# A change to a kernel

A Trainium2 kernel in Tile. Each change is traced through the code before it is run; then its result is given, and at the end why.

## The inputs

From the reference program:

~~~python
D_MODEL = 2048
BATCH = 1
SEQ = 256
DEPTH = 1
D_MIX = D_MODEL
DA_WIDTH = D_MIX // 2
DA_HEADS = 8
DA_HEAD_V = DA_WIDTH // DA_HEADS
DA_HEAD_QK = DA_HEAD_V // 2
GLA_WIDTH = D_MIX - DA_WIDTH
GLA_HEADS = 4
GLA_KEY_DIM = GLA_WIDTH // 2
GLA_HEAD_K = GLA_KEY_DIM // GLA_HEADS
GLA_HEAD_V = GLA_WIDTH // GLA_HEADS
GLA_GATE_RANK = 16
GLA_GATE_NORMALIZER = 16.0
GLA_CHUNK = 64
Q_BLOCK = 128
D_FF = ((8 * D_MODEL // 3 + 255) // 256) * 256
CONV_WIDTH = 3
NORM_EPS = 1e-6
N_MOD = 6
PROJ_SIZES = (DA_WIDTH, DA_WIDTH, DA_WIDTH,
              GLA_KEY_DIM, GLA_KEY_DIM, GLA_WIDTH,
              GLA_WIDTH, GLA_GATE_RANK)
N_PROJ = sum(PROJ_SIZES)
PROJ_SPLITS = tuple(int(s) for s in np.cumsum(PROJ_SIZES)[:-1])
kernel_name = "hybrid_diffattn_gla_convffn_adaln"
_drawn_inputs = setup_inputs
def setup_inputs(seed: int = 0) -> dict:
    key = jax.random.key(seed)
    ks = jax.random.split(key, 20)
    n = jax.random.normal
    f = jnp.float32
    return {
        "x": n(ks[0], (BATCH, SEQ, D_MODEL), f),
        "c": n(ks[1], (BATCH, D_MODEL), f),
        "w_ada": n(ks[2], (DEPTH, D_MODEL, N_MOD * D_MODEL), f) * D_MODEL ** -0.5,
        "b_ada": n(ks[3], (DEPTH, N_MOD * D_MODEL), f) * 0.02,
        "g_mix_norm": 1.0 + 0.02 * n(ks[4], (DEPTH, D_MODEL), f),
        "w_in": n(ks[5], (DEPTH, D_MODEL, N_PROJ), f) * D_MODEL ** -0.5,
        "diff_lambda": 0.1 * n(ks[6], (DEPTH, 4, DA_HEAD_QK), f),
        "g_diff_subln": 1.0 + 0.02 * n(ks[7], (DEPTH, DA_HEAD_V), f),
        "w_gk_up": n(ks[8], (DEPTH, GLA_GATE_RANK, GLA_KEY_DIM), f) * GLA_GATE_RANK ** -0.5,
        "b_gk": 0.02 * n(ks[9], (DEPTH, GLA_KEY_DIM), f),
        "g_gla_norm": 1.0 + 0.02 * n(ks[10], (DEPTH, GLA_HEAD_V), f),
        "w_o": n(ks[11], (DEPTH, D_MIX, D_MODEL), f) * D_MIX ** -0.5,
        "g_ffn_norm": 1.0 + 0.02 * n(ks[12], (DEPTH, D_MODEL), f),
        "w_up": n(ks[13], (DEPTH, D_MODEL, 2 * D_FF), f) * D_MODEL ** -0.5,
        "w_conv": n(ks[14], (DEPTH, CONV_WIDTH, D_FF), f) * CONV_WIDTH ** -0.5,
        "b_conv": 0.02 * n(ks[15], (DEPTH, D_FF), f),
        "w_down": n(ks[16], (DEPTH, D_FF, D_MODEL), f) * D_FF ** -0.5,
        "g_final": 1.0 + 0.02 * n(ks[17], (D_MODEL,), f),
    }
def setup_inputs(seed=0):
    import zlib
    import numpy as np
    out = dict(_drawn_inputs(seed))
    spreads = {}
    factors = {'g_mix_norm': 4.398,
     'g_diff_subln': 62.624,
     'b_gk': 23.42,
     'g_gla_norm': 31.189,
     'g_ffn_norm': 13.275,
     'b_conv': 21.309,
     'g_final': 23.784}
    for name, (base, spread) in spreads.items():
        noise = np.random.default_rng([zlib.crc32(name.encode()), seed]).standard_normal(out[name].shape)
        drawn = base * np.exp(spread * noise) if base else spread * noise
        out[name] = __import__('jax').numpy.asarray(drawn.astype(out[name].dtype))
    for name, factor in factors.items():
        out[name] = (out[name] * factor).astype(out[name].dtype)
    return out
~~~

## The kernel

This version passes the check below. Parts that the changes do not touch are left out, as marked.

~~~python
import math
from contextlib import ExitStack
import concourse.bass as bass
from concourse import mybir
from concourse._compat import with_exitstack
F32 = mybir.dt.float32
F32R = mybir.dt.float32r
BF16 = mybir.dt.bfloat16
U8 = mybir.dt.uint8
AF = mybir.ActivationFunctionType
ALU = mybir.AluOpType
AX = mybir.AxisListType
P = 128
T = 256
NTB = T // P
D = 2048
KT = D // P
KGROUPS = (2, 4, 4, 6)
DA_HEADS = 8
GLA_HEADS = 4
D_FF = 5632
NCH = D_FF // 512
FT = D_FF // P
EPS = 1e-6
DA_SCALE = 64 ** -0.5
GLA_SCALE = 128 ** -0.5
LAM_INIT = 0.8 - 0.6 * math.exp(-0.3 * 0)
NLEV = 7
R_K, R_LAST, R_LATER, R_WO, R_SP, R_UP = 1.2, 1.0, 0.3, 0.3, 1.05, 0.25
F_GLA, F_DA0, F_DA1 = 2.2, 1.5, 1.6
TAIL_O = 2
TAIL_D = 2
ADA1 = (2, 2, 2, 2, 2, 2, 2, 2)
UGROUPS = (4, 4, 8)
NSP = 7
NK = 9
FIRST_PE = (1, 3, 15)
C_DQ, C_DK, C_DV, C_GQ, C_GK, C_GV, C_GG, C_LOW = 0, 1024, 2048, 3072, 3584, 4096, 5120, 6144
@with_exitstack
def tile_decoder_layer(
    ctx: ExitStack, tc, x, c, w_ada, b_ada, g_mix_norm, w_in, diff_lambda, g_diff_subln,
    w_gk_up, b_gk, g_gla_norm, w_o, g_ffn_norm, w_up, w_conv, b_conv, w_down, g_final, out,
):
    nc = tc.nc
    PSUM = bass.MemoryType.PSUM
    V, A, G, PE = nc.vector, nc.scalar, nc.gpsimd, nc.tensor
    const = ctx.enter_context(tc.tile_pool(name="const", bufs=1))
    xpool = ctx.enter_context(tc.tile_pool(name="xpool", bufs=1))
    accp = ctx.enter_context(tc.tile_pool(name="accp", bufs=2))
    stage = ctx.enter_context(tc.tile_pool(name="stage", bufs=1))
    ktp = ctx.enter_context(tc.tile_pool(name="ktp", bufs=8))
    RAW, WH, WL = 5, 3, 3
    w_ada_v = w_ada[0].rearrange("(kt p) n -> p kt n", p=P)
    w_in_v = w_in[0].rearrange("(kt p) n -> p kt n", p=P)
    w_o_v = w_o[0].rearrange("(kt p) n -> p kt n", p=P)
    w_up_v = w_up[0].rearrange("(kt p) n -> p kt n", p=P)
    w_down_v = w_down[0].rearrange("(kt p) n -> p kt n", p=P)
    def kt_tile(name):
        return ktp.tile([P, 2, 2, T], F32R, tag="kt", name=name)
    bg, credit, rate = [], [0.0], [0.0]
    fg, fcredit, frate = [], [0.0], [0.0]
    def fstep():
        while fg:
            if next(fg[0], "end") != "end":
                return
            fg.pop(0)
    def fdrain():
        while fg:
            fstep()
    def step():
        while bg:
            if next(bg[0][1], "end") != "end":
                return
            bg.pop(0)
    def drain(name):
        while any(n == name for n, _ in bg):
            step()
    def load_unit(view, kt, c0):
        credit[0] += rate[0]
        while credit[0] >= 1.0:
            credit[0] -= 1.0
            step()
        fcredit[0] = fcredit[0] + frate[0] if fg else 0.0
        while fcredit[0] >= 1.0:
            fcredit[0] -= 1.0
            fstep()
        raw = stage.tile([P, 2, 512], F32, tag="raw", name="raw", bufs=RAW)
        nc.sync.dma_start(out=raw, in_=view[:, kt:kt + 2, c0:c0 + 512])
        h = stage.tile([P, 2, 512], F32R, tag="wh", name="wh", bufs=WH)
        l = stage.tile([P, 2, 512], F32R, tag="wl", name="wl", bufs=WL)
        A.activation(h, raw, AF.Copy)
        V.tensor_tensor(l, raw, h, op=ALU.subtract)
        return h, l
    def b_block(ps, view, c0, kts, xt, first, last, done=None, tail=0):
        units = kts[::2]
        rest = None
        groups = [[kt] for kt in units[:len(units) - tail]] + ([units[-tail:]] if tail else [])
        for gi, group in enumerate(groups):
            ws = [(kt, *load_unit(view, kt, c0)) for kt in group]
            seq = [(kt, h, l, j, m) for kt, h, l in ws for j in range(2) for m in range(4)]
            if len(group) > 1:
                seq.sort(key=lambda x: x[4] // 2)
            for kt, h, l, j, m in seq:
                k = kt + j
                ms = slice(m * P, (m + 1) * P)
                for i, (w, xx) in enumerate(((h, 0), (h, 1), (l, 0))):
                    PE.matmul(
                        ps[:, m * T:(m + 1) * T], w[:, j, ms], xt[k][:, xx, :],
                        start=(first and k == kts[0] and m % 2 == 0 and i == 0),
                        stop=(last and k == kts[-1] and m % 2 == 1 and i == 2),
                        skip_group_check=True,
                    )
                if rest:
                    rest = (rest[0] - 1, rest[1])
                    if rest[0] == 0:
                        rest[1]()
                        rest = None
                if done and k == kts[-1] and m % 2:
                    done(m - 1)
                    after = done(m)
                    if rest:
                        rest[1]()
                    rest = (4, after) if after else None
            if rest and group is groups[-1]:
                rest[1]()
    def a_block(ps, view, c0, kts, xt, first, last, tbs=(0, 1)):
        for kt in kts[::2]:
            h, l = load_unit(view, kt, c0)
            for j in range(2):
                k = kt + j
                for tb in tbs:
                    tsl = slice(tb * P, (tb + 1) * P)
                    for i, (w, xx) in enumerate(((h, 0), (l, 0), (h, 1))):
                        PE.matmul(
                            ps[:, tb * 512:(tb + 1) * 512], xt[k][:, xx, tsl], w[:, j, :],
                            start=(first and k == kts[0] and i == 0),
                            stop=(last and k == kts[-1] and i == 2),
                            skip_group_check=True,
                        )
    ident = const.tile([P, P], F32, name="ident")
    G.memset(ident, 0.0)
    G.affine_select(out=ident, in_=ident, compare_op=ALU.not_equal, fill=1.0, base=0,
                    pattern=[[-1, P]], channel_multiplier=1)
    ones = const.tile([P, P], F32, name="ones")
    V.memset(ones, 1.0)
    EPSN = {P: 0, T: 1, D: 2}
    epsn = const.tile([P, 3], F32, name="epsn")
    for n, i in EPSN.items():
        V.memset(epsn[:, i:i + 1], n * EPS)
    def exp_ln_tables():
        tc.keep_in_program_order(A.preload_act_table_set("natural_log_exp_and_others"))
    def rsqrt_m2(dst, src, n, t):
        A.activation(dst, src, AF.Ln, bias=epsn[:, EPSN[n]:EPSN[n] + 1])
        A.activation(dst, dst, AF.Exp, scale=-0.5)
        V.tensor_tensor(t, dst, dst, op=ALU.mult)
        V.scalar_tensor_tensor(t, src, n * EPS, t, op0=ALU.add, op1=ALU.mult)
        V.scalar_tensor_tensor(dst, t, -3.0, dst, op0=ALU.add, op1=ALU.mult)
    vecs = [c[0], g_mix_norm[0], g_ffn_norm[0]]
    cols = const.tile([P, 3 * KT], F32, name="cols")
    bcol = const.tile([P, 6 * KT], F32, name="bcol")
    nconv = const.tile([P, 4, FT], F32, name="nconv")
    xT = xpool.tile([P, KT, T], F32, name="xT")
    s2 = const.tile([P, KT], F32, name="s2")
    sh2 = const.tile([P, KT], F32, name="sh2")
    gt1 = const.tile([P, KT], F32, name="gt1")
    gt2 = const.tile([P, KT], F32, name="gt2")
    w_ada4 = w_ada_v.rearrange("p kt (s n) -> p kt s n", n=D)
    CK, GM, GF = 0, KT, 2 * KT
    def ada_gen(segs, width, c0, finish, psp, on_pe=()):
        n = width * len(segs)
        per = 1024 // n
        acc = accp.tile([P, n], F32, tag="acc", name="acc")
        ps, began = None, False
        n_end = sum(k in on_pe for k in (KT - 2, KT - 1)) // 2 * 2
        if on_pe:
            ps = psp().tile([P, 512], F32, tag="ms", name="ps_mod")
        def columns(src, col):
            for i in range(n // P):
                PE.matmul(ps[:, i:i + 1], src[:, i * P:(i + 1) * P], col, start=(not began and i == 0),
                          stop=False, skip_group_check=True)
        for kt in range(0, KT, per):
            raw = stage.tile([P, per, n], F32, tag="raw", name="raw_a", bufs=RAW)
            rv = raw.rearrange("p k (s n) -> p k s n", n=width)
            if per == 1:
                nc.sync.dma_start(out=rv[:, 0], in_=w_ada4[:, kt, segs[0]:segs[-1] + 1, c0:c0 + width])
            else:
                for i, sg in enumerate(segs):
                    nc.sync.dma_start(
                        out=rv[:, :, i], in_=w_ada4[:, kt:kt + per, sg, c0:c0 + width])
            for j in range(per):
                col = cols[:, CK + kt + j:CK + kt + j + 1]
                if kt + j in on_pe:
                    columns(raw[:, j], col)
                    began = True
                elif kt + j == 0:
                    A.activation(acc, raw[:, j], AF.Copy, scale=col)
                else:
                    V.scalar_tensor_tensor(acc, raw[:, j], col, acc, op0=ALU.mult, op1=ALU.add)
            if kt + per == KT - n_end or kt + per == KT and not n_end:
                if not on_pe:
                    ps = psp().tile([P, 512], F32, tag="ms", name="ps_mod")
                columns(acc, ones[:, 0:1])
            yield
        finish(ps)
        yield
    def mod_cols(s_out, sh_out, seg, g_off, k0, n):
        def finish(ps):
            a, b = k0, k0 + n
            V.tensor_tensor(sh_out[:, a:b], ps[:, 0:n], bcol[:, seg * KT + a:seg * KT + b], op=ALU.add)
            V.tensor_tensor(s_out[:, a:b], ps[:, n:2 * n],
                            bcol[:, (seg + 1) * KT + a:(seg + 1) * KT + b], op=ALU.add)
            V.scalar_tensor_tensor(s_out[:, a:b], s_out[:, a:b], 1.0, cols[:, g_off + a:g_off + b],
                                   op0=ALU.add, op1=ALU.mult)
        return finish
    def gate_cols(dst, seg, hf):
        def finish(ps):
            V.tensor_tensor(dst[:, hf * 8:(hf + 1) * 8], ps[:, 0:8],
                            bcol[:, seg * KT + hf * 8:seg * KT + (hf + 1) * 8], op=ALU.add)
        return finish
    def norm_T(tmp, rst, s_col, sh_col, k0, name, gran):
        res = kt_tile(name)
        val = tmp.tile([P, 2, T], F32, tag="xv", name="xv", bufs=2)
        for j in range(0, 2, gran):
            js = slice(j, j + gran)
            V.tensor_tensor(val[:, js], xT[:, k0 + j:k0 + j + gran],
                            rst.unsqueeze(1).to_broadcast([P, gran, T]), op=ALU.mult)
            for i in range(j, j + gran):
                k = k0 + i
                if gran == 1:
                    A.activation(res[:, 0, i], val[:, i], AF.Identity, scale=s_col[:, k:k + 1],
                                 bias=sh_col[:, k:k + 1])
                A.activation(val[:, i], val[:, i], AF.Identity, scale=s_col[:, k:k + 1], bias=sh_col[:, k:k + 1])
            if gran > 1:
                A.activation(res[:, 0, js], val[:, js], AF.Copy)
            V.tensor_tensor(res[:, 1, js], val[:, js], res[:, 0, js], op=ALU.subtract)
        return [res[:, :, i] for i in range(2)]
    p1 = ExitStack()
    c1 = p1.enter_context(tc.tile_pool(name="c1", bufs=1))
    prj = p1.enter_context(tc.tile_pool(name="prj", bufs=1))
    t1 = p1.enter_context(tc.tile_pool(name="t1", bufs=1))
    psm = p1.enter_context(tc.tile_pool(name="psm", bufs=2, space=PSUM))
    pss = p1.enter_context(tc.tile_pool(name="pss", bufs=4, space=PSUM))
    tc.keep_in_program_order(A.preload_act_table_set("silu_and_others"))
    colst = t1.tile([3 * KT, P], F32, tag="w4", name="colst", bufs=3)
    bst = t1.tile([6 * KT, P], F32, tag="w4", name="bst", bufs=3)
    for i, v in enumerate(vecs):
        (nc.sync, nc.scalar, nc.scalar)[i].dma_start(
            out=colst[i * KT:(i + 1) * KT], in_=v.rearrange("(r p) -> r p", p=P))
    nc.scalar.dma_start(out=bst, in_=b_ada[0].rearrange("(r p) -> r p", p=P))
    ps = pss.tile([P, 512], F32, tag="ms", name="ps_cols")
    PE.transpose(ps[:, 0:3 * KT], colst, ident[0:3 * KT, 0:3 * KT])
    V.tensor_copy(cols, ps[:, 0:3 * KT])
    A.activation(cols[:, CK:CK + KT], cols[:, CK:CK + KT], AF.Silu)
    exp_ln_tables()
    V.tensor_scalar(cols[:, GM:GM + 2 * KT], cols[:, GM:GM + 2 * KT], -0.5 * math.sqrt(D), None, op0=ALU.mult)
    ps = pss.tile([P, 512], F32, tag="ms", name="ps_bcol")
    PE.transpose(ps[:, 0:6 * KT], bst, ident[0:6 * KT, 0:6 * KT])
    A.activation(bcol, ps[:, 0:6 * KT], AF.Copy)
    xtok = [[ktp.tile([P, D // 2], F32, tag="kt", name=f"xtok{tb}{hf}") for hf in range(2)] for tb in range(NTB)]
    for tb in range(NTB):
        for hf in range(2):
            nc.scalar.dma_start(out=xtok[tb][hf], in_=x[0, tb * P:(tb + 1) * P, hf * 1024:(hf + 1) * 1024])
    s1 = c1.tile([P, KT], F32, name="s1")
    sh1 = c1.tile([P, KT], F32, name="sh1")
    causal = c1.tile([P, NTB, T], BF16, name="causal")
    wlow2 = c1.tile([P, KT, 32], F32R, name="wlow2")
    gdiff = c1.tile([P, P], F32, name="gdiff")
    ggla = c1.tile([P, T], F32, name="ggla")
    lam2 = c1.tile([P, 2], F32, name="lam2")
    neglam = c1.tile([P, 1], F32, name="neglam")
    identh = c1.tile([P, DA_HEADS, P], BF16, name="identh")
    cmat = c1.tile([P, NLEV + 2, P], F32R, name="cmat")
    masks = c1.tile([P, NLEV, P], U8, name="masks")
    lowT = c1.tile([64, T], F32, name="lowT")
    def setup_consts():
        dlam = t1.tile([P, 6, 64], F32, tag="w4", name="dlam", bufs=3)
        dl2 = dlam[:, 4:6]
        wlow = t1.tile([P, KT, 16], F32, tag="w4", name="wlow", bufs=3)
        cz = t1.tile([P, NTB, T], F32, tag="w4", name="cz", bufs=3)
# ... lines 280 to 289 left out
        V.tensor_reduce(lam2, dl2, axis=AX.X, op=ALU.add)
# ... lines 291 to 293 left out
        for tb in range(NTB):
# ... lines 295 to 301 left out
        for l in range(NLEV + 2):
            cf = t1.tile([P, P], F32, tag="w4", name="cf", bufs=3)
# ... lines 304 to 324 left out
        for l in range(NLEV):
            h = 1 << l
            nb = P // (2 * h)
            mf = t1.tile([P, P], F32, tag="w4", name="mf", bufs=3)
# ... lines 329 to 336 left out
    BLOCKS = [
# ... lines 338 to 342 left out
    BLOCKS, LATER = BLOCKS[:NK], BLOCKS[NK:]
    pj = {n: prj.tile([P, 1024], F32, name=f"pj_{n}") for n, _, _ in BLOCKS}
    def silu_gates():
        for hp in range(2):
            A.activation(pj[f"gg{hp}"], pj[f"gg{hp}"], AF.Silu)
        exp_ln_tables()
        for hp in range(2):
            gv = pj[f"gg{hp}"].rearrange("p (a b) -> p a b", b=T)
            V.tensor_tensor(gv, gv, ggla.unsqueeze(1).to_broadcast([P, 4, T]), op=ALU.mult)
    lsh = c1.tile([P, NTB, 512], F32R, name="lsh")
    lsl = c1.tile([P, NTB, 512], F32R, name="lsl")
    def log_decay():
        wgk = t1.tile([64, 512], F32, tag="w4", name="wgk", bufs=3)
# ... lines 356 to 359 left out
        for tb in range(NTB):
            ps = pss.tile([P, 512], F32, tag="ms", name="ps_z")
            PE.matmul(ps, lowT[:, tb * P:(tb + 1) * P], wgk, start=True, stop=True)
            e = t1.tile([P, 512], F32, tag="w4", name="lse", bufs=3)
            m = t1.tile([P, 512], F32, tag="w4", name="lsm", bufs=3)
# ... lines 365 to 371 left out
    def finish_T(ps, dst, xi):
        n = ps.shape[1] // T
        pv = ps.rearrange("p (n t) -> p n t", t=T)
        A.activation(dst[:, 0, xi:xi + n], pv, AF.Copy)
        V.tensor_tensor(dst[:, 1, xi:xi + n], pv, dst[:, 0, xi:xi + n], op=ALU.subtract)
    Ws, gates_ready = {}, []
    def gla_a(hd):
        hp, hh = hd // 2, hd % 2
        if hd % 2 == 0:
            W = [t1.tile([P, 4, NTB, P], F32, tag=f"W{i}", name=f"W{i}") for i in range(2)]
        else:
            W = [prj.tile([P, 4, NTB, P], F32, tag=f"pj_{n}", name=f"W_{n}") for n in ("dk1", "dv1")]
        hsl = slice(hd * P, (hd + 1) * P)
        for tb in range(NTB):
            for half in range(2):
                ps = pss.tile([P, 512], F32, tag="ms", name="ps_e")
# ... lines 388 to 407 left out
        for tb, src in ((0, kv), (1, qv)):
# ... lines 409 to 411 left out
    def gla_b(hd):
        W = Ws[hd]
# ... lines 414 to 416 left out
        at = t1.tile([P, 3, P], F32, tag="at", name="at", bufs=2)
        a01 = at[:, 0:2]
        for e in range(0, NLEV + 1, 2):
            ps = pss.tile([P, 512], F32, tag="ms", name="ps_a")
# ... lines 421 to 434 left out
        pc = pss.tile([P, 512], F32, tag="ms", name="ps_c")
# ... lines 436 to 438 left out
        po = pss.tile([P, 512], F32, tag="ms", name="ps_o")
# ... lines 440 to 444 left out
        ss, rr, rt = (t1.tile([P, NTB], F32, tag=f"ogs{i}", name=f"ogs{i}", bufs=2) for i in range(3))
        sq = t1.tile([P, T], F32, tag="ogq", name="ogq", bufs=2)
        for tb in range(NTB):
# ... lines 448 to 453 left out
        for tb in range(NTB):
# ... lines 455 to 457 left out
    def gla_T(hd):
        hp, hh = hd // 2, hd % 2
        mixT[4 + hd] = kt_tile(f"mixT{4 + hd}")
        pt = pss.tile([P, 512], F32, tag="ms", name="ps_t")
        for i in range(2):
            for tb in range(NTB):
                c0 = tb * 512 + hh * T + i * P
                PE.transpose(pt[:, i * T + tb * P:i * T + (tb + 1) * P], pj[f"gg{hp}"][:, c0:c0 + P], ident)
        finish_T(pt, mixT[4 + hd], 0)
    da_st = {}
    def da_a(h):
        b, hb = h // 4, h % 4
        q, k = pj[f"dq{b}"], pj[f"dk{b}"]
        st = t1.tile([P, NTB, 8], F32, tag="st", name="st", bufs=3)
        pt = prj.tile([P, NTB, 2, T], F32, tag=("pj_gv0", "pj_gv1")[h % 2], name="pt")
        ps = [pss.tile([P, 512], F32, tag="ms", name=f"ps_s{m}") for m in range(2)]
# ... lines 474 to 492 left out
    def da_b(h):
# ... lines 494 to 496 left out
        pd_ps = pss.tile([P, 512], F32, tag="ms", name="ps_pd")
        V.reciprocal(st[:, :, 4:6], st[:, :, 2:4])
        V.scalar_tensor_tensor(st[:, :, 6:7], st[:, :, 5:6], neglam[:, 0:1], st[:, :, 2:3],
                               op0=ALU.mult, op1=ALU.mult)
        for tb in range(NTB):
            n = (tb + 1) * P
            V.scalar_tensor_tensor(ptile[:, tb, 0, 0:n], ptile[:, tb, 1, 0:n], st[:, tb, 6:7],
                                   ptile[:, tb, 0, 0:n], op0=ALU.mult, op1=ALU.add)
        for i, (tb, kb) in enumerate(((0, 0), (1, 0), (1, 1))):
            PE.transpose(pd_ps[:, i * P:(i + 1) * P], ptile[:, tb, 0, kb * P:(kb + 1) * P], ident)
        pdT = t1.tile([P, 3, P], F32, tag="at", name="pdT", bufs=2)
        A.activation(pdT, pd_ps[:, 0:384].rearrange("p (a b) -> p a b", b=P), AF.Copy)
        yield
        po = pss.tile([P, 512], F32, tag="ms", name="ps_od")
        v0, v1 = (v[:, tb * 512 + hb * P:tb * 512 + (hb + 1) * P] for tb in range(2))
        PE.matmul(po[:, 0:P], pdT[:, 0], v0, start=True, stop=True, skip_group_check=True)
        PE.matmul(po[:, P:2 * P], pdT[:, 1], v0, start=False, stop=False, skip_group_check=True)
        PE.matmul(po[:, P:2 * P], pdT[:, 2], v1, start=False, stop=True, skip_group_check=True)
        yield
        o = pj[f"dq{b}"][:, hb * T:(hb + 1) * T].rearrange("p (t n) -> p t n", t=NTB)
        sq = t1.tile([P, P], F32, tag="odr", name="odq", bufs=1)
        ss, rr, rt = (t1.tile([P, NTB], F32, tag=f"ods{i}", name=f"ods{i}", bufs=2) for i in range(3))
        for tb in range(NTB):
            A.activation(sq, po[:, tb * P:(tb + 1) * P], AF.Square, scale=st[:, tb, 4:5],
                         accum_out=ss[:, tb:tb + 1])
        rsqrt_m2(rr, ss, P, rt)
        V.tensor_tensor(rr, rr, st[:, :, 4], op=ALU.mult)
        for tb in range(NTB):
            V.scalar_tensor_tensor(o[:, tb], po[:, tb * P:(tb + 1) * P], rr[:, tb:tb + 1], gdiff,
                                   op0=ALU.mult, op1=ALU.mult)
        yield
    def da_T(hp):
        b, hb = hp // 2, hp % 2 * 2
        mixT[hp] = kt_tile(f"mixT{hp}")
        pt = pss.tile([P, 512], F32, tag="ms", name="ps_ot")
        for i in range(2):
            for tb in range(NTB):
                c0 = (hb + i) * T + tb * P
                PE.transpose(pt[:, i * T + tb * P:i * T + (tb + 1) * P], pj[f"dq{b}"][:, c0:c0 + P], ident)
        finish_T(pt, mixT[hp], 0)
    psp = [pss]
    def get_ps():
        return psp[0]
    KG = [list(range(sum(KGROUPS[:g]), sum(KGROUPS[:g + 1]))) for g in range(len(KGROUPS))]
    ada1 = {}
    for g, n in enumerate(ADA1):
        k0 = sum(ADA1[:g])
        ada1.update({k: f"ada1_{g}" for k in range(k0, k0 + n)})
        bg.append((f"ada1_{g}", ada_gen((0, 1), n * P, k0 * P, mod_cols(s1, sh1, 0, GM, k0, n), get_ps,
                                        FIRST_PE if g == 0 else ())))
    for hf in range(2):
        bg.append(("gt1", ada_gen((2,), 1024, hf * 1024, gate_cols(gt1, 2, hf), get_ps)))
    for g in range(4):
        bg.append((f"ada2_{g}", ada_gen((3, 4), 512, g * 512, mod_cols(s2, sh2, 3, GF, 4 * g, 4), get_ps)))
    for hf in range(2):
        bg.append(("gt2", ada_gen((5,), 1024, hf * 1024, gate_cols(gt2, 5, hf), get_ps)))
    def steps(n):
        for _ in range(n):
            step()
    mixT = [None] * (KT // 2)
    def both(*gens):
        gens = list(gens)
        while gens:
            for g in list(gens):
                if next(g, "end") == "end":
                    gens.remove(g)
                else:
                    yield
    def gla():
        for hd in range(GLA_HEADS + 1):
            yield from both(*([gla_b(hd - 1)] if hd else []), *([gla_a(hd)] if hd < GLA_HEADS else []))
    def da(b):
        hs = list(range(4 * b, 4 * b + 4))
        for i in range(5):
            yield from both(*([da_b(hs[i - 1])] if i else []), *([da_a(hs[i])] if i < 4 else []))
            if b and i and i % 2 == 0:
                da_T(hs[i - 1] // 2)
                yield
    hT = []
    def need(kts):
        while len(hT) <= kts[-1]:
            k = len(hT)
            drain(ada1[k])
            hT.extend(norm_T(t1, rst1, s1, sh1, k, f"hT{k}", 1 if k == 0 else 2))
    def in_block(bi, ps, kts, first, last):
        n, c0, tr = BLOCKS[bi]
        need(kts)
        (b_block if tr else a_block)(ps, w_in_v, c0, kts, hT, first, last)
        if bi != 1:
            return
        if kts[0] == 0:
            setup_consts()
        pl = pss.tile([P, 512], F32, tag="ms", name="ps_low")
        for k in kts:
            for xx in range(2):
                PE.matmul(pl[0:32, 0:T], wlow2[:, k, :], hT[k][:, xx, :],
                          start=(k == kts[0] and xx == 0), stop=(k == kts[-1] and xx == 1))
        if kts[0] == 0:
            A.activation(lowT[0:32], pl[0:32, 0:T], AF.Copy)
        else:
            V.tensor_tensor(lowT[0:32], pl[0:32, 0:T], lowT[0:32], op=ALU.add)
    steps(5)
    rst1 = c1.tile([P, T], F32, name="rst1")
    rst2 = const.tile([P, T], F32, name="rst2")
    ps_r = pss.tile([P, 512], F32, tag="ms", name="ps_r")
    for tb in range(NTB):
        sq = t1.tile([P, D // 2], F32, tag="w4", name="sq", bufs=3)
        sqa = c1.tile([P, 4], F32, name="sqa", bufs=2)
        for hf in range(2):
            tc.keep_in_program_order(
                A.activation(sq, xtok[tb][hf], AF.Square, accum_out=sqa[:, hf:hf + 1]))
        V.tensor_tensor(sqa[:, 0:1], sqa[:, 0:1], sqa[:, 1:2], op=ALU.add)
        rsqrt_m2(sqa[:, 2:3], sqa[:, 0:1], D, sqa[:, 3:4])
        dg = t1.tile([P, P], F32, tag="w4", name="dg", bufs=3)
# ... lines 611 to 613 left out
    for k in range(0, KT, 2):
        ps = pss.tile([P, 512], F32, tag="ms", name="ps_xT")
# ... lines 616 to 621 left out
    for g, kts in enumerate(KG):
        last = g == len(KG) - 1
        rate[0] = R_LAST if last else R_K
        def open_block(bi):
            ps = psm.tile([P, 1024], F32, tag="mm", name="ps_mm")
            if g:
                A.activation(ps, pj[BLOCKS[bi][0]], AF.Copy)
            return ps
# ... lines 630 to 654 left out
    rate[0] = R_LATER
    for n, c0, tr in LATER:
# ... lines 657 to 660 left out
        pj[n] = prj.tile([P, 1024], F32, tag=f"pj_{n}", name=f"pj_{n}")
        ps = psm.tile([P, 1024], F32, tag="mm", name="ps_mm")
# ... lines 663 to 672 left out
    KO = list(range(8, 16)) + list(range(0, 8))
    sqs = t1.tile([P, T], F32, tag="odq", name="sqs", bufs=1)
    ps_q = pss.tile([P, 512], F32, tag="ms", name="ps_q")
    def wo_part(nb, ps, a, b):
        mix = [mixT[k // 2][:, :, k % 2] if mixT[k // 2] is not None else None for k in range(KT)]
        def done(m):
            k = nb * 4 + m
            V.scalar_tensor_tensor(xT[:, k], ps[:, m * T:(m + 1) * T], gt1[:, k:k + 1], xT[:, k],
                                   op0=ALU.mult, op1=ALU.add)
            if k == 0:
                A.activation(sqs, xT[:, k], AF.Square)
                return
            sq = t1.tile([P, T], F32, tag="ogq", name="sq2", bufs=2)
            A.activation(sq, xT[:, k], AF.Square)
            if k < KT - 2:
                V.tensor_tensor(sqs, sq, sqs, op=ALU.add)
            if k == KT - 3:
                PE.matmul(ps_q[:, 0:T], ones, sqs, start=True, stop=False)
            if k >= KT - 2:
                PE.matmul(ps_q[:, 0:T], ones, sq, start=False, stop=(k == KT - 1))
        b_block(ps, w_o_v, nb * 512, KO[a:b], mix, a == 0, b == KT, done if b == KT else None,
                TAIL_O if nb == 3 else 0)
    rate[0] = R_WO
    po = [psm.tile([P, 1024], F32, tag="mm", name="ps_o") for _ in range(2)]
    for a, b in ((0, 8), (8, 12), (12, 16)):
        if b == KT:
            fdrain()
        for nb in range(2):
            wo_part(nb, po[nb], a, b)
    for j in range(4):
        cst = t1.tile([FT, P], F32, tag="w4", name="cst", bufs=3)
        src = w_conv[0, j] if j < 3 else b_conv[0]
        nc.scalar.dma_start(out=cst, in_=src.rearrange("(r p) -> r p", p=P))
        ps = pss.tile([P, 512], F32, tag="ms", name="ps_cv")
        PE.transpose(ps[:, 0:FT], cst, ident[0:FT, 0:FT])
        A.activation(nconv[:, j], ps[:, 0:FT], AF.Copy)
    for nb in range(2, 4):
        wo_part(nb, psm.tile([P, 1024], F32, tag="mm", name="ps_o"), 0, KT)
    rate[0] = 0.0
    drain("ada2_0")
    rt2 = t1.tile([P, T], F32, tag="ogq", name="rt2", bufs=2)
    rsqrt_m2(rst2, ps_q[:, 0:T], D, rt2)
    h2T = []
    def need2(tmp, kts):
        while len(h2T) <= kts[-1]:
            k = len(h2T)
            drain(f"ada2_{k // 4}")
            h2T.extend(norm_T(tmp, rst2, s2, sh2, k, f"h2T{k}", 1 if k == 0 else 2))
    UG = [list(range(sum(UGROUPS[:g]), sum(UGROUPS[:g + 1]))) for g in range(len(UGROUPS))]
    need2(t1, UG[0])
    p1.close()
    actp = ctx.enter_context(tc.tile_pool(name="actp", bufs=1))
    t2 = ctx.enter_context(tc.tile_pool(name="t2", bufs=1))
    psm = ctx.enter_context(tc.tile_pool(name="psm2", bufs=3, space=PSUM))
    pss = ctx.enter_context(tc.tile_pool(name="pss2", bufs=2, space=PSUM))
    psp[0] = pss
    spill = [actp.tile([P, 2, 1024], F32, tag=f"act{ch}", name=f"spill{ch}") for ch in range(NSP)]
    def up_block(ch, i, g, kts):
        ps = psm.tile([P, 1024], F32, tag="mm", name="ps_h")
        if g:
            A.activation(ps, spill[ch][:, i], AF.Copy)
        b_block(ps, w_up_v, (D_FF, 0)[i] + ch * 512, kts, h2T, g == 0, True)
        return ps
    for g, kts in enumerate(UG[:-1]):
        rate[0] = R_SP
        for ch in range(NSP):
            for i in range(2):
                if ch == NSP - 1 and i == 1:
                    rate[0] = 0.0
                    need2(t2, UG[g + 1])
                A.activation(spill[ch][:, i], up_block(ch, i, g, kts), AF.Copy)
    act = []
    rate[0] = R_UP
    for ch in range(NCH):
        first, kts = (len(UG) - 1, UG[-1]) if ch < NSP else (0, list(range(KT)))
        gv = up_block(ch, 0, first, kts).rearrange("p (m t) -> p m t", t=T)
        y = t2.tile([P, 4, T], F32, tag="w4", name="y", bufs=3)
        for m in range(4):
            f = ch * 4 + m
            A.activation(y[:, m], gv[:, m], AF.Identity, scale=nconv[:, 2, f:f + 1], bias=nconv[:, 3, f:f + 1])
            for s in (1, 2):
                V.scalar_tensor_tensor(y[:, m, s:T], gv[:, m, 0:T - s], nconv[:, 2 - s, f:f + 1], y[:, m, s:T],
                                       op0=ALU.mult, op1=ALU.add)
        A.activation(y, y, AF.Gelu)
        uv = up_block(ch, 1, first, kts).rearrange("p (m t) -> p m t", t=T)
        V.tensor_tensor(y, uv, y, op=ALU.mult)
        a = actp.tile([P, 2, 4, T], F32R, tag=f"act{ch}", name=f"act{ch}")
        A.activation(a[:, 0], y, AF.Copy)
        V.tensor_tensor(a[:, 1], y, a[:, 0], op=ALU.subtract)
        act += [a[:, :, m] for m in range(4)]
    exp_ln_tables()
    gfin = [ktp.tile([P, D // 2], F32, tag="kt", name=f"gfin{hf}") for hf in range(2)]
    for hf in range(2):
        nc.scalar.dma_start(out=gfin[hf], in_=g_final[hf * 1024:(hf + 1) * 1024].partition_broadcast(P))
        A.activation(gfin[hf], gfin[hf], AF.Copy, scale=-0.5 * math.sqrt(D))
    z = [[ktp.tile([P, D // 2], F32, tag="kt", name=f"z{tb}{hf}") for hf in range(2)] for tb in range(NTB)]
    ssq3 = const.tile([P, NTB, 8], F32, name="ssq3")
    ss3, rst3, rt3 = (const.tile([P, NTB], F32, name=n) for n in ("ss3", "rst3", "rt3"))
    KD = list(range(FT))
    for nb in range(4):
        ps = psm.tile([P, 1024], F32, tag="mm", name="ps_d")
        def done(m, nb=nb, ps=ps):
            k = nb * 4 + m
            V.scalar_tensor_tensor(xT[:, k], ps[:, m * T:(m + 1) * T], gt2[:, k:k + 1], xT[:, k],
                                   op0=ALU.mult, op1=ALU.add)
            if m % 2 == 0:
                return
            def back():
                c0 = (k - 1) % 8 * P
                for tb in range(NTB):
                    pt = pss.tile([P, 512], F32, tag="ms", name="ps_y")
                    for j in range(2):
                        PE.transpose(pt[:, j * P:(j + 1) * P], xT[:, k - 1 + j, tb * P:(tb + 1) * P], ident)
                    sq = t2.tile([P, T], F32, tag="xv", name="sq3", bufs=2)
                    def square():
                        A.activation(sq, pt[:, 0:T], AF.Square, accum_out=ssq3[:, tb, k // 2:k // 2 + 1])
                    def scale():
                        V.tensor_tensor(z[tb][nb // 2][:, c0:c0 + T], pt[:, 0:T],
                                        gfin[nb // 2][:, c0:c0 + T], op=ALU.mult)
                    for f in ((square, scale), (scale, square))[tb]:
                        f()
            return back
        b_block(ps, w_down_v, nb * 512, KD, act, True, True, done if nb else None, TAIL_D if nb == 3 else 0)
        if nb == 0:
            rate[0] = 0.0
            drain("gt2")
            for m in range(4):
                back = done(m)
                if m % 2:
                    back()
    V.tensor_reduce(ss3, ssq3, axis=AX.X, op=ALU.add)
    rsqrt_m2(rst3, ss3, D, rt3)
    for tb in range(NTB):
        for hf in range(2):
            hs = slice(hf * 1024, (hf + 1) * 1024)
            zz = z[tb][hf]
            if hf == 0:
                V.tensor_scalar(zz, zz, rst3[:, tb:tb + 1], None, op0=ALU.mult)
            else:
                A.activation(zz, zz, AF.Copy, scale=rst3[:, tb:tb + 1])
            (nc.sync, nc.scalar)[hf].dma_start(out=out[0, tb * P:(tb + 1) * P, hs], in_=zz)
_INS = ['x', 'c', 'w_ada', 'b_ada', 'g_mix_norm', 'w_in', 'diff_lambda', 'g_diff_subln', 'w_gk_up', 'b_gk',
        'g_gla_norm', 'w_o', 'g_ffn_norm', 'w_up', 'w_conv', 'b_conv', 'w_down', 'g_final']
_OUTS = [((1, 256, 2048), 'float32')]
def kernel(**inputs):
    import numpy as _np
    import concourse.bacc as _bacc
    import concourse.tile as _tile
    from concourse import mybir as _mybir
    from concourse.bass_utils import run_bass_kernel_spmd as _run
    nc = _bacc.Bacc("TRN2", target_bir_lowering=False, num_devices=1)
    arrays, args = {}, []
    for name in _INS:
        a = _np.ascontiguousarray(inputs[name])
        arrays[f"in_{name}_dram"] = a
        args.append(nc.dram_tensor(f"in_{name}_dram", a.shape, _mybir.dt.from_np(a.dtype), kind="ExternalInput").ap())
    for i, (shape, dtype) in enumerate(_OUTS):
        dt = _mybir.dt.from_np(_np.dtype(dtype))
        args.append(nc.dram_tensor(f"out_{i}_dram", shape, dt, kind="ExternalOutput").ap())
    with _tile.TileContext(nc, schedule_with_timeline_sim=True) as tc:
        tile_decoder_layer(tc, *args)
    r = _run(nc, [arrays], core_ids=[0])
    got = tuple(r.results[0][f"out_{i}_dram"] for i in range(len(_OUTS)))
    return got[0]
~~~

## The check

Each version is built for the chip and then run in the instruction-level simulator with its race detector on. The run must end, and the outputs must be finite and agree with the reference within bounds. A version can fail by a data race, a semaphore race, a deadlock, NaN or inf, wrong values, a read of memory that it has not written, or a refusal by the build. The simulator fills memory that was never written with NaN and refuses most reads of bytes that still belong to an earlier tile. Tile gives a tile its slot at its first write; tiles of one tag take their slots in the order in which the code first writes them, while other ready work may be reordered; a deadlock over slots is found when the kernel is built.

## Change 1, to the kernel above

~~~diff
--- before.py
+++ after.py
@@ -29,7 +29,7 @@
 R_K, R_LAST, R_LATER, R_WO, R_SP, R_UP = 1.2, 1.0, 0.3, 0.3, 1.05, 0.25
 F_GLA, F_DA0, F_DA1 = 2.2, 1.5, 1.6
 TAIL_O = 2
-TAIL_D = 2
+TAIL_D = 3
 ADA1 = (2, 2, 2, 2, 2, 2, 2, 2)
 UGROUPS = (4, 4, 8)
 NSP = 7
@@ -123,20 +123,26 @@
                     rest = (4, after) if after else None
             if rest and group is groups[-1]:
                 rest[1]()
-    def a_block(ps, view, c0, kts, xt, first, last, tbs=(0, 1)):
-        for kt in kts[::2]:
-            h, l = load_unit(view, kt, c0)
-            for j in range(2):
+    def a_block(ps, view, c0, kts, xt, first, last, done=None, tail=0):
+        units = kts[::2]
+        groups = [[kt] for kt in units[:len(units) - tail]] + ([units[-tail:]] if tail else [])
+        for group in groups:
+            ws = [(kt, *load_unit(view, kt, c0)) for kt in group]
+            seq = [(kt, h, l, j, tb) for kt, h, l in ws for j in range(2) for tb in range(NTB)]
+            if len(group) > 1:
+                seq.sort(key=lambda x: x[4])
+            for kt, h, l, j, tb in seq:
                 k = kt + j
-                for tb in tbs:
-                    tsl = slice(tb * P, (tb + 1) * P)
-                    for i, (w, xx) in enumerate(((h, 0), (l, 0), (h, 1))):
-                        PE.matmul(
-                            ps[:, tb * 512:(tb + 1) * 512], xt[k][:, xx, tsl], w[:, j, :],
-                            start=(first and k == kts[0] and i == 0),
-                            stop=(last and k == kts[-1] and i == 2),
-                            skip_group_check=True,
-                        )
+                tsl = slice(tb * P, (tb + 1) * P)
+                for i, (w, xx) in enumerate(((h, 0), (l, 0), (h, 1))):
+                    PE.matmul(
+                        ps[:, tb * 512:(tb + 1) * 512], xt[k][:, xx, tsl], w[:, j, :],
+                        start=(first and k == kts[0] and i == 0),
+                        stop=(last and k == kts[-1] and i == 2),
+                        skip_group_check=True,
+                    )
+                if done and k == kts[-1]:
+                    done(tb)
     ident = const.tile([P, P], F32, name="ident")
     G.memset(ident, 0.0)
     G.affine_select(out=ident, in_=ident, compare_op=ALU.not_equal, fill=1.0, base=0,
@@ -163,10 +169,9 @@
     s2 = const.tile([P, KT], F32, name="s2")
     sh2 = const.tile([P, KT], F32, name="sh2")
     gt1 = const.tile([P, KT], F32, name="gt1")
-    gt2 = const.tile([P, KT], F32, name="gt2")
     w_ada4 = w_ada_v.rearrange("p kt (s n) -> p kt s n", n=D)
     CK, GM, GF = 0, KT, 2 * KT
-    def ada_gen(segs, width, c0, finish, psp, on_pe=()):
+    def ada_gen(segs, width, c0, finish, psp, on_pe=(), by_rows=False):
         n = width * len(segs)
         per = 1024 // n
         acc = accp.tile([P, n], F32, tag="acc", name="acc")
@@ -196,12 +201,12 @@
                     A.activation(acc, raw[:, j], AF.Copy, scale=col)
                 else:
                     V.scalar_tensor_tensor(acc, raw[:, j], col, acc, op0=ALU.mult, op1=ALU.add)
-            if kt + per == KT - n_end or kt + per == KT and not n_end:
+            if not by_rows and (kt + per == KT - n_end or kt + per == KT and not n_end):
                 if not on_pe:
                     ps = psp().tile([P, 512], F32, tag="ms", name="ps_mod")
                 columns(acc, ones[:, 0:1])
             yield
-        finish(ps)
+        finish(acc if by_rows else ps)
         yield
     def mod_cols(s_out, sh_out, seg, g_off, k0, n):
         def finish(ps):
@@ -548,8 +553,9 @@
         bg.append(("gt1", ada_gen((2,), 1024, hf * 1024, gate_cols(gt1, 2, hf), get_ps)))
     for g in range(4):
         bg.append((f"ada2_{g}", ada_gen((3, 4), 512, g * 512, mod_cols(s2, sh2, 3, GF, 4 * g, 4), get_ps)))
+    gt2_acc = []
     for hf in range(2):
-        bg.append(("gt2", ada_gen((5,), 1024, hf * 1024, gate_cols(gt2, 5, hf), get_ps)))
+        bg.append(("gt2", ada_gen((5,), 1024, hf * 1024, gt2_acc.append, get_ps, by_rows=True)))
     def steps(n):
         for _ in range(n):
             step()
@@ -741,6 +747,12 @@
                     rate[0] = 0.0
                     need2(t2, UG[g + 1])
                 A.activation(spill[ch][:, i], up_block(ch, i, g, kts), AF.Copy)
+    def to_tokens(k):
+        pt = pss.tile([P, 512], F32, tag="ms", name="ps_y")
+        for j in range(2):
+            for tb in range(NTB):
+                PE.transpose(pt[:, j * T + tb * P:j * T + (tb + 1) * P], xT[:, k + j, tb * P:(tb + 1) * P], ident)
+        A.activation(xT[:, k:k + 2], pt.rearrange("p (a b) -> p a b", b=T), AF.Copy)
     act = []
     rate[0] = R_UP
     for ch in range(NCH):
@@ -756,61 +768,65 @@
         A.activation(y, y, AF.Gelu)
         uv = up_block(ch, 1, first, kts).rearrange("p (m t) -> p m t", t=T)
         V.tensor_tensor(y, uv, y, op=ALU.mult)
+        if ch < KT // 2:
+            to_tokens(2 * ch)
         a = actp.tile([P, 2, 4, T], F32R, tag=f"act{ch}", name=f"act{ch}")
         A.activation(a[:, 0], y, AF.Copy)
         V.tensor_tensor(a[:, 1], y, a[:, 0], op=ALU.subtract)
         act += [a[:, :, m] for m in range(4)]
     exp_ln_tables()
     gfin = [ktp.tile([P, D // 2], F32, tag="kt", name=f"gfin{hf}") for hf in range(2)]
+    gt2 = [ktp.tile([P, D // 2], F32, tag="kt", name=f"gt2{hf}") for hf in range(2)]
     for hf in range(2):
-        nc.scalar.dma_start(out=gfin[hf], in_=g_final[hf * 1024:(hf + 1) * 1024].partition_broadcast(P))
+        hs = slice(hf * 1024, (hf + 1) * 1024)
+        nc.scalar.dma_start(out=gfin[hf], in_=g_final[hs].partition_broadcast(P))
+        nc.scalar.dma_start(
+            out=gt2[hf], in_=b_ada[0, 5 * D + hf * 1024:5 * D + (hf + 1) * 1024].partition_broadcast(P))
         A.activation(gfin[hf], gfin[hf], AF.Copy, scale=-0.5 * math.sqrt(D))
-    z = [[ktp.tile([P, D // 2], F32, tag="kt", name=f"z{tb}{hf}") for hf in range(2)] for tb in range(NTB)]
-    ssq3 = const.tile([P, NTB, 8], F32, name="ssq3")
+    def gate_rows():
+        rate[0] = 0.0
+        drain("gt2")
+        for hf in range(2):
+            for q in range(2):
+                qs = slice(q * 512, (q + 1) * 512)
+                ps = pss.tile([P, 512], F32, tag="ms", name="ps_g")
+                PE.matmul(ps, ones, gt2_acc[hf][:, qs], start=True, stop=True)
+                V.tensor_tensor(gt2[hf][:, qs], ps, gt2[hf][:, qs], op=ALU.add)
+    ssq3 = const.tile([P, NTB, 4], F32, name="ssq3")
     ss3, rst3, rt3 = (const.tile([P, NTB], F32, name=n) for n in ("ss3", "rst3", "rt3"))
     KD = list(range(FT))
+    def finish_tokens(tb):
+        ts = slice(tb, tb + 1)
+        V.tensor_reduce(ss3[:, ts], ssq3[:, tb], axis=AX.X, op=ALU.add)
+        rsqrt_m2(rst3[:, ts], ss3[:, ts], D, rt3[:, ts])
+        for hf in range(2):
+            z = ktp.tile([P, D // 2], F32, tag="kt", name=f"z{tb}{hf}")
+            zv = z.rearrange("p (a b) -> p a b", b=P)
+            src = xT[:, hf * 8:(hf + 1) * 8, tb * P:(tb + 1) * P]
+            if hf == 0:
+                V.tensor_scalar(zv, src, rst3[:, ts], None, op0=ALU.mult)
+            else:
+                A.activation(zv, src, AF.Copy, scale=rst3[:, ts])
+            (nc.sync, nc.scalar)[hf].dma_start(
+                out=out[0, tb * P:(tb + 1) * P, hf * 1024:(hf + 1) * 1024], in_=z)
     for nb in range(4):
         ps = psm.tile([P, 1024], F32, tag="mm", name="ps_d")
-        def done(m, nb=nb, ps=ps):
-            k = nb * 4 + m
-            V.scalar_tensor_tensor(xT[:, k], ps[:, m * T:(m + 1) * T], gt2[:, k:k + 1], xT[:, k],
-                                   op0=ALU.mult, op1=ALU.add)
-            if m % 2 == 0:
-                return
-            def back():
-                c0 = (k - 1) % 8 * P
-                for tb in range(NTB):
-                    pt = pss.tile([P, 512], F32, tag="ms", name="ps_y")
-                    for j in range(2):
-                        PE.transpose(pt[:, j * P:(j + 1) * P], xT[:, k - 1 + j, tb * P:(tb + 1) * P], ident)
-                    sq = t2.tile([P, T], F32, tag="xv", name="sq3", bufs=2)
-                    def square():
-                        A.activation(sq, pt[:, 0:T], AF.Square, accum_out=ssq3[:, tb, k // 2:k // 2 + 1])
-                    def scale():
-                        V.tensor_tensor(z[tb][nb // 2][:, c0:c0 + T], pt[:, 0:T],
-                                        gfin[nb // 2][:, c0:c0 + T], op=ALU.mult)
-                    for f in ((square, scale), (scale, square))[tb]:
-                        f()
-            return back
-        b_block(ps, w_down_v, nb * 512, KD, act, True, True, done if nb else None, TAIL_D if nb == 3 else 0)
+        def done(tb, nb=nb, ps=ps):
+            xs = xT[:, 4 * nb:4 * nb + 4, tb * P:(tb + 1) * P]
+            cs = slice(nb % 2 * 512, (nb % 2 + 1) * 512)
+            dx, sq = (t2.tile([P, 4, P], F32, tag="xv", name=t, bufs=2) for t in ("dx", "sq3"))
+            V.tensor_tensor(dx, ps[:, tb * 512:(tb + 1) * 512].rearrange("p (a b) -> p a b", b=P),
+                            gt2[nb // 2][:, cs].rearrange("p (a b) -> p a b", b=P), op=ALU.mult)
+            V.tensor_tensor(xs, xs, dx, op=ALU.add)
+            A.activation(sq, xs, AF.Square, accum_out=ssq3[:, tb, nb:nb + 1])
+            V.tensor_tensor(xs, xs, gfin[nb // 2][:, cs].rearrange("p (a b) -> p a b", b=P), op=ALU.mult)
+            if nb == 3:
+                finish_tokens(tb)
+        a_block(ps, w_down_v, nb * 512, KD, act, True, True, done if nb else None, TAIL_D if nb == 3 else 0)
         if nb == 0:
-            rate[0] = 0.0
-            drain("gt2")
-            for m in range(4):
-                back = done(m)
-                if m % 2:
-                    back()
-    V.tensor_reduce(ss3, ssq3, axis=AX.X, op=ALU.add)
-    rsqrt_m2(rst3, ss3, D, rt3)
-    for tb in range(NTB):
-        for hf in range(2):
-            hs = slice(hf * 1024, (hf + 1) * 1024)
-            zz = z[tb][hf]
-            if hf == 0:
-                V.tensor_scalar(zz, zz, rst3[:, tb:tb + 1], None, op0=ALU.mult)
-            else:
-                A.activation(zz, zz, AF.Copy, scale=rst3[:, tb:tb + 1])
-            (nc.sync, nc.scalar)[hf].dma_start(out=out[0, tb * P:(tb + 1) * P, hs], in_=zz)
+            gate_rows()
+            for tb in range(NTB):
+                done(tb)
 _INS = ['x', 'c', 'w_ada', 'b_ada', 'g_mix_norm', 'w_in', 'diff_lambda', 'g_diff_subln', 'w_gk_up', 'b_gk',
         'g_gla_norm', 'w_o', 'g_ffn_norm', 'w_up', 'w_conv', 'b_conv', 'w_down', 'g_final']
 _OUTS = [((1, 256, 2048), 'float32')]
~~~

### Trace

1. Hunks in order.
- `TAIL_D` goes from 2 to 3: the last group of units for nb = 3, tags "wh" and "wl".
- `a_block` loses `tbs`, gains `done` and `tail`, and sorts a tail group by `tb`.
- The const tile `gt2` (64 B per partition) goes away.
- `ada_gen` gains `by_rows`: no PSUM tile, and `finish` receives `acc`.
- The two gt2 generators append their `acc` to `gt2_acc`.
- `to_tokens(k)` transposes `xT[:, k:k+2]` in place through one "ms" bank, for ch 0..7.
- `gt2` becomes two "kt" tiles loaded from `b_ada`; `gate_rows` adds the modulation sums.
- `ssq3` shrinks to `[P, NTB, 4]`; `finish_tokens` and the new `done(tb)` replace `back` and the closing loop; `w_down` runs through `a_block`.

2. `a_block` without a tail. `xt[k][:, xx, tsl]` with `act[k] = a[:, :, m]` is [128, 128], the stationary operand. `w[:, j, :]` is [128, 512]. Output `ps[:, tb*512:(tb+1)*512]` is 2048 B, one bank. FF row k = 4·ch + m agrees with unit kt, j of `w_down_v`. The start flag is set at k = 0, i = 0, once for each bank; since tb 0 and tb 1 are separate banks, neither clears the other's bits. The stop is at k = 43, i = 2. Products h·x0, l·x0 and h·x1 are the same three as in `b_block`.

3. Tail of 3. There are 22 units; 19 singles, then [38, 40, 42]. Do three loaded units fit? WH = 3 and WL = 3, so units 38, 40 and 42 take one slot each, each waiting only for a matmul group traced earlier. RAW = 5 covers the raws. The sort is stable: all tb = 0 matmuls in k order 38..43, then tb = 1. `done(0)` comes after k = 43 of tb 0. No fourth load follows inside the group, so no cycle arises.

4. `done(0)` while PE continues. VectorE reads bank 0 of `ps` while PE writes bank 1. The Trainium skill's PSUM page makes a collision a matter of one bank and quadrant, so these differ. Tile orders the read behind the tb = 0 matmuls. Without a tail, k = 43 tb 0 also precedes its `done`.

5. Other callers of `a_block`. `in_block` passes seven positional arguments, which match. Calls in the partly omitted LATER loop and around `close_block` are not printed; no claim rests on them.

6. gt2 generators. n = 1024, per = 1, 16 loads. At kt = 0 `A.activation(acc, ..., scale=col)` writes the whole accumulator, and kt 1..15 add to it. `on_pe` is empty and `by_rows` is set, so `columns` is never called and `ps` stays None; `finish(acc)` does not touch it. Can an accumulator be overwritten before `gate_rows`? Tag "acc" has 2 slots, and the queue ends with gt2 hf 0 and hf 1, so the two kept tiles hold both slots and no later `acc` is requested. They in turn wait for the ada2_2 and ada2_3 accumulators, whose reader `columns(acc, ones[:, 0:1])` is traced before. That closes it.

7. `gate_rows`. `drain("gt2")` steps until both generators have ended, hence two appended entries, in order hf 0, hf 1. `PE.matmul(ps, ones, gt2_acc[hf][:, qs])` sums 128 partitions and gives every token row the same 512 values in one bank. Bias: `b_ada[0, 5*D + hf*1024 : ...]` is segment 5, as `gate_cols(gt2, 5, hf)` had. The add reads one PSUM and one SBUF input, which VectorE allows. The four quarters fill both tiles before `done(0)` for nb = 0, which is called afterwards. "ms" has 2 banks, each released after its add.

8. `to_tokens`. Is any feature-layout read of `xT` still to come? `norm_T` reads it through `need2`; UG is 0-3, 4-7, 8-15. UG[0] precedes `p1.close()`, UG[1] runs in spill pass g = 0, and UG[2] in pass g = 1. All are traced before ch = 0 of the last loop, and Tile keeps write after read. `wo_part` updates ended earlier still.

9. Its indices. For k = 2, j = 1, tb = 1: `xT[:, 3, 128:256]` (features by tokens) goes to `pt[:, 384:512]`, then back to `xT[:, 3, 128:256]` as tokens by features of block 3. ch 0, 3, 7 give k = 0, 6, 14: all 16 blocks are covered once. Four transposes fill the bank, so the copy reads only written elements, and none accumulates. The copy into `xT` follows the four PE reads by dependency, through `pt`.

10. PSUM space: "mm" 3 × 2 banks plus "ms" 2 = 8. No pool changes.

11. "kt" slots, 8 of 4096 B. The eight `h2T` tiles end with ch = 10. Then come gfin0, gt20, gfin1, gt21, then z00, z01, z10, z11: exactly eight, so none of the z tiles waits for another tile of this set. No cycle.

12. `done(tb)`. For nb = 2, tb = 1: `xs = xT[:, 8:12, 128:256]`, features 1024..1535; `gt2[1][:, 0:512]`, `gfin[1][:, 0:512]` and `ps[:, 512:1024]` all carry the same features. nb = 3 uses columns 512:1024 of tile 1. `dx` and `sq3` are [P, 4, P], 2048 B, as "xv" was for [P, 2, T]; two slots alternate dx, sq, dx, sq, each freed by an op traced earlier. The square reads `xs` after the gated add and before the gfin product; same-tile dependencies keep that order. The accumulator output sums the free dimension, here 4·128 values, into `ssq3[:, tb, nb:nb+1]`.

13. `finish_tokens(tb)` at nb = 3. Columns nb 0..3 of `ssq3[:, tb]` are written: nb 0 by the explicit loop, 1..3 by `a_block`. The reduce gives [P, 1]. `rsqrt_m2` yields −2/√, and gfin carries −0.5·√D, so signs and scale cancel as before. All 16 `xs` blocks of this tb are multiplied by gfin before the final scale. `zv` [P, 8, P] fills all 1024 columns of z, then the DMA to a distinct rectangle of `out` waits on that write.

14. ScalarE functions: the new ones are Copy amid Gelu work and Square, Ln, Exp after `exp_ln_tables()`. Copy is in every set by the Trainium skill's ScalarE page, so no wrong table is read.

15. Weighing. No fault is met in the printed lines. The riskiest new access is the in-place relayout of `xT`, closed by `need2(t2, UG[g + 1])` being traced before the final loop; next is keeping two accumulators, closed by the gt2 entries being last in `bg`. The remaining risk is the unprinted callers of `a_block` and how the builder treats the 3-D accumulating Square. The forecast is a pass.

Verdict before the run: it passes the check (chance of passing: 90 in 100).

### Result

The version passed the check. It also gave the right result on a Trainium2 chip.

## Why change 1 passed

A near version was refused by the build:

~~~text
ValueError: Not enough space for pool "t2" with 20 kb per partition, max_allocated=0 in MemoryType.SB. There was 16.25 kb per partition left
  Pool allocated at kernel.py:731
  line 849, in kernel: tile_decoder_layer(tc, *args)
~~~

From that version to this one:

~~~diff
--- before.py
+++ after.py
@@ -815,5 +815,5 @@
             xs = xT[:, 4 * nb:4 * nb + 4, tb * P:(tb + 1) * P]
             cs = slice(nb % 2 * 512, (nb % 2 + 1) * 512)
-            dx, sq = (t2.tile([P, 4, P], F32, tag=t, name=t, bufs=2) for t in ("xv", "sq3"))
+            dx, sq = (t2.tile([P, 4, P], F32, tag="xv", name=t, bufs=2) for t in ("dx", "sq3"))
             V.tensor_tensor(dx, ps[:, tb * 512:(tb + 1) * 512].rearrange("p (a b) -> p a b", b=P),
                             gt2[nb // 2][:, cs].rearrange("p (a b) -> p a b", b=P), op=ALU.mult)
~~~

The place where this most easily breaks is SBUF space for pool "t2". Its largest tag is "w4" with three slots of [P, 4, T] F32, 4096 B each, 12 KiB. Tag "xv" has two slots: `norm_T` called as `need2(t2, UG[g + 1])` needs [P, 2, T], 2048 B, and the new `dx` and `sq3` tiles are [P, 4, P], also 2048 B. Both new tiles carry `tag="xv"`, so the tag keeps its size and costs 4 KiB; t2 totals 16 KiB.

The near version used `tag=t` over `("xv", "sq3")`. That opens a third tag in t2, beside "w4" and "xv", with two more 2048 B slots, 4 KiB, giving the message's "20 kb" against "16.25 kb per partition left". The shared tag fits with 0.25 KiB to spare. The deciding rule, that each tag has its own `bufs` slots sized to its largest tile, agrees with that arithmetic, and the message gives the limit.

Sharing is safe because `done` writes dx, then sq, and each slot's last access, the add into `xs` that reads dx or the Square that writes sq, is traced before the slot is wanted again. The relayout of `xT` also holds: the last `norm_T` reads it before the final loop, and later reads use tokens by features.

The trace in hindsight. The forecast was right. Step 12 came nearest the fragile place: it gives `dx` and `sq3` as 2048 B in two slots of "xv". It never added up t2, and no step sums SBUF; step 10 counts only PSUM banks. So the 16 KiB against 16.25 KiB left was not weighed, and step 15 names the `xT` relayout and the kept accumulators instead. Step 5 left open the other callers of `a_block` in the left-out lines; the pass settles that they build and give right values. It also settles the doubt in step 15 over the 3-D accumulating Square, in the simulator and, by the stated chip result, on the chip.

To carry over. When a change adds scratch tiles to a nearly full SBUF pool, sum each tag as its slot count times its largest tile and compare with the space left; whether a tile reuses a tag or opens one can decide the build.
